# A change to a kernel

A Trainium2 kernel in raw Bass. Each change is traced through the code before it is run; then its result is given, and at the end why.

## The inputs

From the reference program:

~~~python
D_MODEL = 1024
BATCH = 1
SEQ = 256
DEPTH = 2
HEAD_DIM = 64
N_Q_A = 16
N_KV_A = 2
GROUP_A = N_Q_A // N_KV_A
WINDOW = 128
BLOCK = 128
N_H_B = 16
ROT_DIM = HEAD_DIM // 4
ROPE_THETA = 500000.0
D_FF = -(-8 * D_MODEL // (3 * 256)) * 256
N_MIXERS = 2
N_A = (DEPTH + 1) // 2
N_B = DEPTH // 2
QKV_A = (N_Q_A + 2 * N_KV_A) * HEAD_DIM
QKV_B = 3 * N_H_B * HEAD_DIM
EPS = 1e-6
DEPTH_2 = 1
D_MIX = D_MODEL
D_A = D_MIX // 2
D_B = D_MIX - D_A
N_HEADS_A = 8
HEAD_DIM_A = D_A // N_HEADS_A
N_GROUPS_B = 8
GROUP_DIM_B = D_B // N_GROUPS_B
CHUNK = 128
CONV_WIDTH = 31
D_IN = 2 * D_A + 2 * D_B
D_FF_2 = -(-8 * D_MODEL // (3 * 256)) * 256
N_MOD = 6
_drawn_inputs = setup_inputs
def setup_inputs(seed=0):
    out = dict(first_inputs(seed))
    for name, value in second_inputs(seed + 1).items():
        if name != "x":
            out[name + "_2"] = value
    return out
def setup_inputs(seed=0):
    import zlib
    import numpy as np
    out = dict(_drawn_inputs(seed))
    spreads = {}
    factors = {'ada_b': 3.793,
     'norm1_g': 4.121,
     'q_norm_a': 8.0,
     'k_norm_a': 8.0,
     'sinks_a': 6.178,
     'b_in_2': 6.057,
     'a_ln_g_2': 18.811,
     'a_ln_b_2': 43.473,
     'b_conv_b_2': 4.953,
     'b_gn_g_2': 7.866,
     'b_gn_b_2': 40.211,
     'out_norm_a_g_2': 3.547,
     'out_norm_b_g_2': 2.994,
     'a_spatial_b_2': 4.201,
     'norm2_g_2': 4.137,
     'ada_f_b_2': 2.717}
    for name, (base, spread) in spreads.items():
        noise = np.random.default_rng([zlib.crc32(name.encode()), seed]).standard_normal(out[name].shape)
        drawn = base * np.exp(spread * noise) if base else spread * noise
        out[name] = __import__('jax').numpy.asarray(drawn.astype(out[name].dtype))
    for name, factor in factors.items():
        out[name] = (out[name] * factor).astype(out[name].dtype)
    return out
~~~

## The kernel

This version passes the check below. Parts that the changes do not touch are left out, as marked.

~~~python
from contextlib import ExitStack
import numpy as np
import concourse.bass as bass
from concourse import mybir
F32 = mybir.dt.float32
F32R = mybir.dt.float32r
BF16 = mybir.dt.bfloat16
I32 = mybir.dt.int32
ALU = mybir.AluOpType
ACT = mybir.ActivationFunctionType
AX_X = mybir.AxisListType.X
P = 128
D = 1024
T = 256
KT = D // P
HD = 64
# ... lines 17 to 25 left out
ROT = HD // 4
SCALE = HD ** -0.5
# ... lines 28 to 30 left out
BANKS = [("qkv_a", 2), ("wo_a", 2), ("gu0", 11), ("dn0", 3), ("qkv_b", 6), ("wo_b", 2), ("gu1", 11),
# ... lines 32 to 39 left out
U0 = starts(UNITS)
BD = starts(BANKS)
GU_BLOCKS = [(11, range(6)), (24, range(6)), (35, range(5))]
DN_BLOCKS = [17, 30, None]
# ... lines 44 to 54 left out
ROWS = [("ada_b", 96), ("ada_b_2", 48), ("ada_f_b", 16), ("norm2_g", 16), ("norm1_g_2", 8),
# ... lines 56 to 58 left out
COL = starts(ROWS)
N_ROWS = sum(n for _, n in ROWS)
# ... lines 61 to 88 left out
    half = ROT // 2
    rot = np.zeros((P, P), np.float32)
    for base in (0, HD):
# ... lines 92 to 101 left out
    for base in (0, HD):
# ... lines 103 to 125 left out
def build(nc, a, out):
    ctx = ExitStack()
    with ctx:
        def sb(name, shape, dt=F32, stack=ctx):
            return stack.enter_context(nc.sbuf_tensor(name, shape, dt))
        def ps(name, shape):
            return ctx.enter_context(nc.psum_tensor(name, shape, F32))
        def sem(name):
            return ctx.enter_context(nc.semaphore(name))
        RAW = sb("RAW", [P, 4, 2048])
        WH = sb("WH", [P, 4, 2048], F32R)
        WL = sb("WL", [P, 4, 2048], F32R)
        ADA = sb("ADA", [P, 2, 4, 512])
        ACC = sb("ACC", [P, 2, 512])
        X = sb("X", [P, KT, T])
        XH = sb("XH", [P, KT, T], F32R)
        XL = sb("XL", [P, KT, T], F32R)
        TMP = sb("TMP", [P, KT, T])
        CONST = sb("CONST", [P, K_W])
        VC = sb("VC", [P, N_ROWS])
        MOD = sb("MOD", [P, 160])
        COND = sb("COND", [P, 2 * KT])
        PART = sb("PART", [P, 16 * (40 - FOLDED)])
        COEF = sb("COEF", [P, KT])
# ... lines 150 to 155 stand in the diff
        s1 = ExitStack()
        with s1:
# ... lines 158 to 168 left out
            QA = sb("QA", [P, 9, T], F32, s1)
# ... lines 170 to 174 left out
            QRS = sb("QRS", [P, 3, 16], F32, s1)
            QN = sb("QN", [P, 4, T], F32, s1)
# ... lines 177 to 179 left out
            SM = sb("SM", [P, 2, 6, 4], F32, s1)
            RS_SUM = sb("RS_SUM", [P, 2, 4], F32, s1)
        s2 = ExitStack()
        with s2:
            QB = sb("QB", [P, KT, T], F32, s2)
# ... lines 185 to 193 left out
        with s3:
            WSP = sb("WSP", [P, 8, P], F32, s3)
            TRIL = sb("TRIL", [P, P], F32, s3)
            WT = sb("WT", [P, 8, P], F32, s3)
            BSB = sb("BSB", [P, 4, P], F32, s3)
# ... lines 199 to 201 left out
            SG = sb("SG", [P, 4, T], F32, s3)
            Y0 = sb("Y0", [P, 4, CONV - 1 + T], F32, s3)
            CV = sb("CV", [P, 4, T], F32, s3)
            UG = sb("UG", [P, 4, T], F32, s3)
            VX = sb("VX", [P, 2, DA], F32, s3)
            VN = sb("VN", [P, 2, DA], F32, s3)
# ... lines 208 to 213 stand in the diff
            OUT = sb("OUT", [P, 2, D], F32, s4)
        MH = sb("MH", [P, FT, T], F32R)
        ML = sb("ML", [P, FT, T], F32R)
# ... lines 217 to 219 left out
        M = ps("M", [P, 8, T])
        AUX = ps("AUX", [P, 8, T])
# ... lines 222 to 227 stand in the diff
            return CONST[:, K0[name]:K0[name] + n]
        def cc(i):
            return CONST[:, K0["cols"] + i:K0["cols"] + i + 1]
        def vc(name, i, n=1):
            return VC[:, COL[name] + i:COL[name] + i + n]
        def mod(layer, chunk, i, n=1):
            at = layer * 48 + chunk * 8 + i
            return MOD[:, at:at + n]
        IDENT, ROTM, BLK, ONES, TNEG, ONEG = (kc(n) for n in ("ident", "rot", "blk", "ones", "tneg", "oneg"))
        XTOK = TMP[:, :, :].rearrange("p (m a) t -> p m (a t)", m=2)
        landed = [sem(f"landed{i}") for i in range(4)]
        h_ready, l_ready, w_used, bank_done = sem("h_ready"), sem("l_ready"), sem("w_used"), sem("bank_done")
        a_landed = [sem(f"a_landed{i}") for i in range(2)]
        early_landed = [[sem(f"early_landed{i}_{h}") for h in range(2)] for i in range(len(EARLY))]
        a_chain, acc_red, mod_ready, acc_turned, part_ready = (sem(n) for n in ("a_chain", "acc_red", "mod_ready", "acc_turned", "part_ready"))
# ... lines 243 to 248 stand in the diff
        c_turned, cond_ready, rows_turned, vc_ready, x_turned = (sem(n) for n in ("c_turned", "cond_ready", "rows_turned", "vc_ready", "x_turned"))
        masks_ready, ang_v, ang_s, trig_ready, sink_ready, gain_ready = (
            sem(n) for n in ("masks_ready", "ang_v", "ang_s", "trig_ready", "sink_ready", "gain_ready"))
        qa_sq, qa_gain, qa_ssq, qa_std, qa_rs, qa_spread, qa_n, qa_rot, qa_c, qa_t2, qa_q, ks_t, ks_ready, v_turn, v_turned, va_ready = (
            sem(n) for n in ("qa_sq", "qa_gain", "qa_ssq", "qa_std", "qa_rs", "qa_spread", "qa_n", "qa_rot", "qa_c", "qa_t2", "qa_q", "ks_t", "ks_ready", "v_turn", "v_turned", "va_ready"))
        sa_s, sa_m, sa_mr, sa_nm, sa_d, sa_p, sa_e, sa_t, sa_r, sa_pn, sa_tr, sa_ptc, sa_o = (
            sem(n) for n in ("sa_s", "sa_m", "sa_mr", "sa_nm", "sa_d", "sa_p", "sa_e", "sa_t", "sa_r", "sa_pn", "sa_tr", "sa_ptc", "sa_o"))
        qb_ev, sb_z, sb_zp, sb_az, sb_ex, sb_ln, sb_sp, sb_e, sb_a, sb_o = (
            sem(n) for n in ("qb_ev", "sb_z", "sb_zp", "sb_az", "sb_ex", "sb_ln", "sb_sp", "sb_e", "sb_a", "sb_o"))
        mx_in, mx_tril, mx_wt_t, mx_wt, mx_pad, mx_sg, mx_y0, cv_c, dg_ready, dg_used, cv_ready, ug_ready = (
# ... lines 259 to 270 left out
        down_src = [kp(a["w_down"][0]), kp(a["w_down"][1]), kp(a["w_ffn_out_2"][0])]
        qkv_a_src, wo_a_src = kp(a["wqkv_a"][0]), kp(a["wo_a"][0])
# ... lines 273 to 278 stand in the diff
            return 32 * ((base + k) // 4 + 1) + 32 * i
        def acc_slot(b):
# ... lines 281 to 338 left out
            def feed_forward(layer):
                base, (b0, steps) = U0[f"gu{layer}"], GU_BLOCKS[layer]
                def step(i, before, first):
                    b = b0 + before
                    for k in range(4):
                        load_gate_up(layer, base + 4 * before, k, i * 512 + (512 * before + 256 * (k // 2)), i)
                        if k % 2 == 1:
                            col = i * 512 + 512 * (first % 12 + b - first)
                            ada_load(ada_src[first // 12], col, b, i, (k // 2,))
                step(0, 0, b0)
                before = 0 if layer == 2 else 1
                with sp.Fori(1 - before, 5 - before) as i:
                    step(i, before, b0 + 1)
                for k in range(2):
                    load_gate_up(layer, base + 20, k, 5 * 512)
                base, b0 = U0[f"dn{layer}"], DN_BLOCKS[layer]
                for k in range(2):
                    load_down(layer, base, k, 2 * k)
                if 5 in steps:
                    ada_block(GU_BLOCKS[layer][0] + 5)
                with sp.Fori(0, 2) as i:
                    for k in range(2, 6):
                        load_down(layer, base, k, i * 8 + 2 * k, i)
                        if k % 2 == 1 and b0 is not None:
                            b = b0 + k // 4
                            ada_load(ada_src[b // 12], i * 1024 + 512 * (b % 12), b, i * 2)
                load_down(layer, base, 10, 20)
# ... lines 366 to 409 left out
        def _(pool):
# ... lines 411 to 415 left out
            def square_sum(n):
# ... lines 417 to 419 left out
                pool.tensor_tensor(SQS[:, :], TMP[:, 0, :], TMP[:, 1, :], ALU.add).then_inc(sq_sum, 1)
                for j in range(2, 4):
                    pool.wait_ge(sq_ready, KT * n + j + 1)
                    pool.wait_ge(sq_sum, 3 * n + j - 1)
                    pool.tensor_tensor(SQS[:, :], SQS[:, :], TMP[:, j, :], ALU.add).then_inc(sq_sum, 1)
            for n in range(5):
                square_sum(n)
            pool.wait_ge(w_used, U0["w_in"])
            pool.dma_start(WSP[:, :, :], a["a_spatial_w_2"][0].rearrange("h t s -> t h s")).then_inc(mx_in, 16)
            pool.dma_start(TRIL[:, :], a["tril"]).then_inc(mx_in, 16)
            for e in range(2):
                pool.dma_start(BSB[HD * e:HD * e + HD, :, :],
                               a["a_spatial_b_2"][0].rearrange("(j e) t -> e j t", e=2)[e].partition_broadcast(HD)).then_inc(mx_in, 16)
            pool.dma_start(LNG[:, :], a["a_ln_g_2"][0].partition_broadcast(P)).then_inc(mx_in, 16)
            pool.dma_start(LNB[:, :], a["a_ln_b_2"][0].partition_broadcast(P)).then_inc(mx_in, 16)
            pool.dma_start(BV[:, :], a["b_in_2"][0, DA:2 * DA].partition_broadcast(P)).then_inc(mx_in, 16)
# ... lines 436 to 438 left out
        def _(act):
            act.dma_start(CONST[:, :], a["kept"]).then_inc(const_in, 16)
            act.dma_start(POSI[:, :], a["positions"][0].partition_broadcast(P)).then_inc(pos_in, 16)
            def high(base, k, i=0):
                s = slot(base, k)
                act.wait_ge(landed[s], landed_by(base, k, i))
                if base + k >= 4:
                    act.wait_ge(w_used, base + k - 3 + 4 * i)
                act.activation(WH[:, s, :], RAW[:, s, :], ACT.Copy).then_inc(h_ready, 1)
            def wait_tile(stage, group, n, last_unit):
                if n < 2:
# ... lines 450 to 464 stand in the diff
                    if n == 6:
# ... lines 466 to 471 stand in the diff
                    for n in range(2):
                        act.wait_ge(bank_done, i * 2 + td + g + 1)
                        act.activation(TMP[:, 2 * g + n, :], M[:, 4 * g + n, :], ACT.Silu).then_inc(silu_ready, 1)
                def product_highs(i, g):
                    for n in range(2):
                        act.wait_ge(midf_ready, i * 4 + m0 + 2 * g + n + 1)
# ... lines 478 to 488 stand in the diff
                    product_highs(i - 1, 0)
                    high(base, 2, i)
                    gates(i - 1, 1)
                    high(base, 3, i)
                    product_highs(i - 1, 1)
# ... lines 494 to 563 left out
            def sa_exp(b):
# ... lines 565 to 567 left out
                for e in range(2):
                    for blk, lo, hi in ((0, 0, P), (1, P, 3 * P)):
                        root = 4 * (b % 4) + 2 * blk + e
                        act.activation(PR[:, b % 2, e, lo:hi], MB[:, 2 - 2 * (b % 2) + e, lo:hi], ACT.Exp,
                                       scale=QRS[:, 1 + b // 4, root:root + 1],
                                       bias=SM[:, b % 2, 1, 2 * e + blk:2 * e + blk + 1],
# ... lines 574 to 576 left out
            def sa_divide(b):
                act.wait_ge(sa_r, b + 1)
                p = b % 2
                for e in range(2):
                    for blk, lo, hi in ((0, 0, P), (1, P, 3 * P)):
                        act.activation(PR[:, p, e, lo:hi], PR[:, p, e, lo:hi], ACT.Copy,
                                       scale=SM[:, p, 5, 2 * e + blk:2 * e + blk + 1]).then_inc(sa_pn, 1)
# ... lines 584 to 586 left out
            for b in range(8):
# ... lines 588 to 597 left out
                act.activation(XH[:, b, :], AUX[:, 4, :], ACT.Copy).then_inc(hh_ready, 1)
                if b in (1, 3, 5):
                    high(U0["wo_a"], (b + 1) // 2)
            feed_forward(0)
            base = U0["qkv_b"]
            def qb_copy(g):
# ... lines 604 to 609 stand in the diff
                else:
                    for m in range(2):
                        if m == 0:
                            act.wait_ge(bank_done, BD["qkv_b"] + g + 1)
                        else:
                            act.wait_ge(w_used, base + 2 * g + 2)
# ... lines 616 to 622 left out
            def sb_weights(h):
# ... lines 624 to 626 left out
                act.activation(AB[:, h % 2, :], AB4[:, 1 + h % 2, 0:384], ACT.Exp).then_inc(sb_a, 1)
            def sb_high(t):
                act.wait_ge(sb_o, 2 * t + 2)
# ... lines 630 to 639 stand in the diff
            high(base, 6)
            high(base, 7)
# ... lines 642 to 660 left out
            sb_high(7)
            feed_forward(1)
# ... lines 663 to 685 stand in the diff
                for q in range(DIAGS):
                    act.wait_ge(dg_used, i * DIAGS + (q - DIAGS + 1))
                    diagonal(i * 2 + q // 4, q)
# ... lines 689 to 713 left out
                wait_tile("w_in", 3, j, base + 7)
# ... lines 715 to 737 left out
        def _(dve):
            GAINS = [("norm1_g", 0), ("norm2_g", 0), ("norm1_g", 8), ("norm2_g", 8), ("norm1_g_2", 0),
                     ("norm2_g_2", 0), ("norm_f_g", 0)]
            def low(base, k, i=0):
                s = slot(base, k)
                dve.wait_ge(h_ready, base + k + 1 + 4 * i)
                dve.tensor_tensor(WL[:, s, :], RAW[:, s, :], WH[:, s, :], ALU.subtract).then_inc(l_ready, 1)
            def ada_sum(b, second, i=0, rows=range(KT)):
                for kt in rows:
                    w = EARLY[b if b < len(EARLY) else 0][:, kt, :]
                    scale = COND[:, KT * second + kt:KT * second + kt + 1]
                    if b < len(EARLY):
                        if kt % 4 == 0:
                            dve.wait_ge(early_landed[b][kt // 4], 16)
                    elif kt % 4 == 0:
                        dve.wait_ge(a_landed[kt // 4], 16 * (b + 1 - len(EARLY)) + 16 * i)
                    acc = ACC[:, acc_slot(b), :]
                    if kt == 0 and b > FOLDED:
                        dve.wait_ge(acc_turned, b - FOLDED + i)
                    elif kt == 0 and b >= len(EARLY):
                        dve.wait_ge(acc_red, b)
                    elif kt == 0 and b >= 2:
                        dve.wait_ge(acc_red, b - 1)
                    if kt == 0:
                        dve.tensor_scalar(acc, w, scale, None, ALU.mult).then_inc(a_chain, 1)
                    else:
                        dve.wait_ge(a_chain, 8 * b + kt + 8 * i)
                        dve.scalar_tensor_tensor(out=acc, in0=w, scalar=scale, in1=acc,
                                                 op0=ALU.mult, op1=ALU.add).then_inc(a_chain, 1)
                    if kt == KT - 1 and b >= FOLDED:
                        ada_part(b, i)
# ... lines 769 to 784 left out
            def wait_tile(stage, group, n, last_unit):
                if n < 2:
                    dve.wait_ge(bank_done, BD[stage] + group + 1)
                else:
                    dve.wait_ge(w_used, last_unit + 1)
            def add_tile(layer, chunk, j, mods):
                if j == 0:
# ... lines 792 to 798 stand in the diff
                if n == 1:
                    dve.wait_ge(vc_ready, ROW_TILES)
# ... lines 801 to 820 stand in the diff
                second = int(layer >= 1)
                def products(i, g):
                    for n in range(2):
                        m = i * 4 + (m0 + 2 * g + n)
                        dve.wait_ge(silu_ready, m + 1)
                        dve.wait_ge(w_used, i * 4 + U0[f"gu{layer}"] + 2 * g + 2)
                        dve.tensor_tensor(TMP[:, 4 + 2 * g + n, :], TMP[:, 2 * g + n, :], M[:, 4 * g + 2 + n, :],
                                          ALU.mult).then_inc(midf_ready, 1)
                def product_lows(i, g):
                    for n in range(2):
                        m = i * 4 + (2 * g + n)
                        dve.wait_ge(midh_ready, m + m0 + 1)
# ... lines 833 to 845 stand in the diff
                    ada_sum(b0, second, i, rows=range(0, 4))
                    product_lows(i - 1, 0)
                    low(base, 2, i)
                    products(i - 1, 1)
# ... lines 850 to 866 left out
                b0 = DN_BLOCKS[layer]
                with dve.Fori(0, 2) as i:
                    low(base, 2, i)
                    low(base, 3, i)
                    if b0 is not None:
                        ada_sum(b0, layer, i * 2)
                    low(base, 4, i)
                    low(base, 5, i)
                    if b0 is not None:
                        ada_sum(b0 + 1, layer, i * 2)
# ... lines 877 to 893 stand in the diff
            A0, A1, A2, A3 = (ANG[:, q, :] for q in range(4))
            dve.tensor_copy(A3, POSI[:, :]).then_inc(ang_v, 1)
            dve.wait_ge(ang_v, 1)
            dve.tensor_scalar(A0, A3, cc(C_INVF), None, ALU.mult).then_inc(ang_v, 1)
# ... lines 898 to 1010 left out
            for b in range(8):
# ... lines 1012 to 1019 left out
                half = KT // 2 * (b % 2)
# ... lines 1021 to 1023 left out
                    low(U0["wo_a"], (b + 1) // 2)
            ada_bias(9)
# ... lines 1026 to 1031 stand in the diff
            def sb_abs(h):
                z = AB4[:, 1 + h % 2, 0:384]
# ... lines 1034 to 1038 left out
                dve.scalar_tensor_tensor(out=AZ[:, h % 3, :], in0=ZP[:, h % 3, :], scalar=-2.0, in1=z,
                                         op0=ALU.mult, op1=ALU.add).then_inc(sb_az, 1)
            def sb_plus(h):
                dve.wait_ge(sb_ln, h + 1)
                if h >= 3:
# ... lines 1044 to 1054 stand in the diff
            low(base, 6)
            low(base, 7)
# ... lines 1057 to 1060 left out
            for h in range(16):
# ... lines 1062 to 1067 left out
                if h < 8:
                    ada_sum(22 + h // 4, 0, rows=range(2 * (h % 4), 2 * (h % 4) + 2))
                if h % 2 == 0 and h >= 2:
                    attn_low(4, (h - 2) // 2)
                if h + 2 < 16:
# ... lines 1073 to 1086 stand in the diff
            low(base, 4)
            low(base, 5)
            for j in range(4):
                dve.wait_ge(mx_sg, j + 1)
                wait_tile("w_in", 1, j, base + 3)
                dve.scalar_tensor_tensor(out=Y0[:, j, CONV - 1:], in0=M[:, 4 + j, :], scalar=vc("b_in_2", 8 + j), in1=SG[:, j, :],
                                         op0=ALU.add, op1=ALU.mult).then_inc(mx_y0, 1)
# ... lines 1094 to 1163 left out
            for j in range(4):
                dve.wait_ge(sp_done, j // 2 + 1)
                bias = BSB[:, j, :].unsqueeze(1).to_broadcast([P, 2, P])
# ... lines 1167 to 1174 left out
            for n in range(4):
                if n < 2:
                    dve.wait_ge(bank_done, BD["w_out"] + 1)
# ... lines 1178 to 1184 stand in the diff
        def _(pe):
            def three(out_ap, wh, wl, xh, xl, start, stop):
                pe.matmul(out_ap, wh, xh, start=start, stop=False, skip_group_check=True)
                pe.matmul(out_ap, wh, xl, start=False, stop=False, skip_group_check=True)
                return pe.matmul(out_ap, wl, xh, start=False, stop=stop, skip_group_check=True)
            def unit(base, k, i, taus, kts, x_of, first, last, by_rows=None, between=None):
# ... lines 1191 to 1193 left out
                if by_rows is not None and not last:
                    for q, kt in enumerate(kts):
                        xh, xl = x_of(kt)
                        pe.wait_ge(hh_ready, KT * by_rows + kt + 1)
                        for n, (tau, col) in enumerate(taus):
                            cols = slice(q * width + col, q * width + col + P)
                            pe.matmul(M[:, tau, :], WH[:, s, cols], xh, start=first and q == 0 and tau % 2 == 0, stop=False,
                                      skip_group_check=True)
                            pe.matmul(M[:, tau, :], WL[:, s, cols], xh, start=False, stop=False, skip_group_check=True)
                        pe.wait_ge(xin_ready, KT * by_rows + kt + 1)
                        for n, (tau, col) in enumerate(taus):
                            cols = slice(q * width + col, q * width + col + P)
# ... lines 1206 to 1211 left out
                for at, (q, n) in enumerate(pairs):
# ... lines 1213 to 1216 left out
                    cols = slice(q * width + col, q * width + col + P)
# ... lines 1218 to 1220 left out
                    if at == len(pairs) - 1:
                        mm.then_inc(w_used, 1)
                    elif ends and tau % 2 == 1:
                        mm.then_inc(bank_done, 1)
                    if between is not None and q == len(kts) - 1 and n < len(taus) - 1:
# ... lines 1226 to 1239 stand in the diff
                row = 2048 // len(kts)
                for m in range(2):
                    for q, kt in enumerate(kts):
                        rows = slice(m * P, m * P + P)
# ... lines 1244 to 1262 left out
            def ada_reduce(b):
# ... lines 1264 to 1266 left out
                for j in range(4):
                    mm = pe.matmul(AUX[:, 6, j:j + 1], ACC[:, acc_slot(b), j * P:(j + 1) * P], cc(C_ONE), start=True, stop=True)
                mm.then_inc(acc_red, 1)
            def mean_square(n, j):
                pe.wait_ge(sq_ready, KT * n + j + 1)
# ... lines 1272 to 1288 stand in the diff
                    mm = pe.matmul(sums[:, n * m:n * m + n], squares[:, m * P:(m + 1) * P], columns,
                                   start=first and m == 0, stop=last, skip_group_check=True)
                return mm
            def spread(out_ap, columns, at, step=1):
                for m in range(2):
                    col = columns[:, at + step * m:at + step * m + 1]
                    mm = pe.matmul(out_ap[:, m * P:(m + 1) * P], col.to_broadcast([P, out_ap.shape[0]]), IDENT,
                                   start=True, stop=True, skip_group_check=True)
                return mm
# ... lines 1298 to 1306 stand in the diff
                        group(base, g, g, i)
                fold_reduce(3 * layer)
                pe.wait_ge(midf_ready, m0 + 18)
                group(base, 10, 0)
                base = U0[f"dn{layer}"]
                def hidden(kt):
                    return MH[:, kt, :], ML[:, kt, :]
                def hidden_at(i, k):
                    def rows(kt):
                        at = bass.ds((i * 8 + kt) * T, T)
                        return MHF[:, at], MLF[:, at]
                    return rows
                pe.wait_ge(midf_ready, m0 + 20)
                pe.wait_ge(mid_ready, m0 + 18)
                down_unit(base, 0, hidden, [4, 5, 6, 7, 0, 1, 2, 3], m0 + 22, True, False)
                down_unit(base, 1, hidden, range(8), None, False, False)
                pe.wait_ge(mid_ready, m0 + 22)
                with pe.Fori(0, 2) as i:
                    for k in range(2, 6):
                        down_unit(base, k, hidden_at(i, k), range(8), None, False, False, i)
                fold_reduce(3 * layer + 1)
                down_unit(base, 10, hidden, range(8), None, False, True)
            def down_unit(base, k, x_of, order, set0_free, first, ending, i=0):
                s = slot(base, k)
                pe.wait_ge(l_ready, base + k + 1 + 4 * i)
                for at, n in enumerate(order):
                    if set0_free is not None and n == 0:
                        pe.wait_ge(midf_ready, set0_free)
                    for q in range(2):
                        xh, xl = x_of(2 * k + q)
                        cols = slice(q * D + n * P, q * D + n * P + P)
# ... lines 1338 to 1518 left out
            def value_rows(k, st, kts, m, half, first, last):
# ... lines 1520 to 1522 left out
                rows = slice(m * P, m * P + P)
# ... lines 1524 to 1534 left out
            def project(c):
# ... lines 1536 to 1539 left out
                if c == 8:
                    pe.wait_ge(qb_ev, 10)
                if c == 16:
                    pe.wait_ge(qb_ev, 14)
                if k < 10:
# ... lines 1545 to 1553 stand in the diff
            pe.wait_ge(qb_ev, 8)
            sb_scores(0)
# ... lines 1556 to 1590 left out
            last_rows = [[(4 * st + n, n * P) for n in range(4)] for st in range(2)]
            unit(U0["wo_b"], 2, 0, last_rows[0], range(4, 8), heads, False, True, by_rows=4)
# ... lines 1593 to 1605 stand in the diff
            pe.wait_ge(mx_y0, 4)
            def two_taps(i, k0, first, last):
                for q in range(DIAGS):
                    j, k = q % 4, q // 4
                    pe.wait_ge(dg_ready, i * DIAGS + (4 * k0 + q + 1))
                    rows = Y0[:, j, bass.ds(i * 2 + (k0 + k), T)] if not isinstance(i, int) else Y0[:, j, k0 + k:k0 + k + T]
                    pe.matmul(AUX[:, j, :], WSP[:, q, :], rows, start=first and k == 0 and j % 2 == 0, stop=last and k == 1,
                              skip_group_check=True).then_inc(dg_used, 1)
# ... lines 1614 to 1630 left out
            taus = [(4 + n, n * P) for n in range(4)]
# ... lines 1632 to 1701 left out
~~~

## The check

Each version is built for the chip and then run in the instruction-level simulator with its race detector on. The run must end, and the outputs must be finite and agree with the reference within bounds. A version can fail by a data race, a semaphore race, a deadlock, NaN or inf, wrong values, a read of memory that it has not written, or a refusal by the build. The simulator fills memory that was never written with NaN and refuses most reads of bytes that still belong to an earlier tile.

## Change 1, to the kernel above

~~~diff
--- before.py
+++ after.py
@@ -150,6 +150,8 @@
         STD = sb("STD", [P, 2])
         RSTD = sb("RSTD", [P, 2])
         SQS = sb("SQS", [P, T])
+        RB = sb("RB", [P, T])
+        BI = sb("BI", [P, 4])
         IDB = sb("IDB", [P, P], BF16)
         MASKA = sb("MASKA", [P, 3 * P], BF16)
         MASKB = sb("MASKB", [P, P], BF16)
@@ -208,6 +210,11 @@
             VST = sb("VST", [P, 2, 8], F32, s3)
             GSTD = sb("GSTD", [P, 16], F32, s3)
             GRS = sb("GRS", [P, 16], F32, s3)
+        s5 = ExitStack()
+        with s5:
+            GAP = sb("GAP", [P, 5376], F32, s5)
+            UH = sb("UH", [P, KT, T + 2], F32R, s5)
+            UL = sb("UL", [P, KT, T + 2], F32R, s5)
         s4 = ExitStack()
         with s4:
             XO = sb("XO", [P, KT, T], F32, s4)
@@ -222,6 +229,8 @@
         MB = M[:, :, :].rearrange("p (b h) t -> p b (h t)", h=2)
         AB4 = AUX[:, :, :].rearrange("p (b h) t -> p b (h t)", h=2)
         ADP = AUX[:, 6, 0:16]
+        FIRST = [AB4[:, 1, 0:T + 2], AB4[:, 2, 0:T + 2], MB[:, 0, 0:T + 2], MB[:, 1, 0:T + 2]]
+        FIRST_BIAS = [AB4[:, 1:3, T], MB[:, 0:2, T]]
         ON_SUMS = [M[:, 1, 0:2], AUX[:, 5, 32:34]]
         ON_SPREAD = [M[:, 0, :], AUX[:, 4, :]]
         def kc(name, n=P):
@@ -243,6 +252,7 @@
         x_ready, sq_ready, sq_sum, ssq_ready, std_ready = (sem(n) for n in ("x_ready", "sq_ready", "sq_sum", "ssq_ready", "std_ready"))
         rstd_ready, rstd_spread, coef_ready, t_ready = (sem(n) for n in ("rstd_ready", "rstd_spread", "coef_ready", "t_ready"))
         hh_ready, xin_ready = sem("hh_ready"), sem("xin_ready")
+        uh_ready, ul_ready, rb_ready, bi_ready, first_scaled = (sem(n) for n in ("uh_ready", "ul_ready", "rb_ready", "bi_ready", "first_scaled"))
         silu_ready, midf_ready, midh_ready, mid_ready = (sem(n) for n in ("silu_ready", "midf_ready", "midh_ready", "mid_ready"))
         crows_in, const_in, early_rows_in, late_rows_in, x_in, pos_in, misc_in = (
             sem(n) for n in ("crows_in", "const_in", "early_rows_in", "late_rows_in", "x_in", "pos_in", "misc_in"))
@@ -273,6 +283,8 @@
         qkv_b_src, wo_b_src = kp(a["wqkv_b"][0]), kp(a["wo_b"][0])
         in_src, out_src = kp(a["w_in_2"][0]), kp(a["w_out_2"][0])
         IN_COLS = [3 * DA, 2 * DA, DA, 0]
+        def unscaled(n, j):
+            return (KT + 1) * (n - 1) + j + 2
         def slot(base, k):
             return (base + k) % 4
         def landed_by(base, k, i):
@@ -450,15 +462,26 @@
                     act.wait_ge(bank_done, BD[stage] + group + 1)
                 else:
                     act.wait_ge(w_used, last_unit + 1)
-            def norm(n, before=None):
+            def norm(n, base=None, before=None):
                 act.preload_act_table(ACT.Sqrt)
+                if base is not None:
+                    act.wait_ge(coef_ready, n + 1)
+                    shifts = mod(n // 2, 3 * (n % 2), 0, KT).unsqueeze(2).to_broadcast([P, KT, 2])
+                    act.activation(UH[:, :, T:T + 2], shifts, ACT.Copy).then_inc(uh_ready, 1)
                 for j in range(KT):
                     act.wait_ge(x_ready, KT * n + j + 1)
+                    if base is not None:
+                        act.activation(UH[:, j, 0:T], X[:, j, :], ACT.Copy, scale=COEF[:, j:j + 1]).then_inc(uh_ready, 1)
                     act.activation(TMP[:, j, :], X[:, j, :], ACT.Square).then_inc(sq_ready, 1)
+                if base is not None:
+                    high(base, 2)
                 act.wait_ge(ssq_ready, n + 1)
                 act.activation(STD[:, :], AUX[:, 0, 0:2], ACT.Sqrt, bias=cc(C_EPS)).then_inc(std_ready, 1)
                 if before is not None:
                     before()
+                if base is not None:
+                    act.wait_ge(rstd_spread, n + 1)
+                    act.activation(RB[:, :], AUX[:, 1, :], ACT.Copy).then_inc(rb_ready, 1)
                 for j in range(KT):
                     act.wait_ge(t_ready, KT * n + j + 1)
                     shift = mod(n // 2, 3 * (n % 2), j)
@@ -466,6 +489,8 @@
                         act.activation(XO[:, j, :], TMP[:, j, :], ACT.Identity, bias=shift).then_inc(xo_ready, 1)
                     else:
                         act.activation(XH[:, j, :], TMP[:, j, :], ACT.Identity, bias=shift).then_inc(hh_ready, 1)
+                    if base is not None and j == 3:
+                        high(base, 3)
             def feed_forward(layer):
                 base, m0, td = U0[f"gu{layer}"], FT * layer, BD[f"gu{layer}"]
                 def gates(i, g):
@@ -478,11 +503,20 @@
                         act.activation(MHF[:, bass.ds((i * 4 + 2 * g + n) * T, T)], TMP[:, 4 + 2 * g + n, :], ACT.Copy).then_inc(midh_ready, 1)
                 high(base, 0)
                 high(base, 1)
-                norm(2 * layer + 1)
+                norm(2 * layer + 1, base)
                 act.preload_act_table(ACT.Silu)
-                high(base, 2)
-                high(base, 3)
-                with act.Fori(1, 5) as i:
+                high(base, 0, 1)
+                high(base, 1, 1)
+                act.wait_ge(bi_ready, 4 * layer + 2)
+                for n in range(2):
+                    act.wait_ge(first_scaled, 12 * layer + n + 1)
+                    act.activation(TMP[:, n, :], TMP[:, 6 + n, :], ACT.Silu, bias=BI[:, n:n + 1]).then_inc(silu_ready, 1)
+                product_highs(0, 0)
+                high(base, 2, 1)
+                gates(0, 1)
+                high(base, 3, 1)
+                product_highs(0, 1)
+                with act.Fori(2, 5) as i:
                     high(base, 0, i)
                     high(base, 1, i)
                     gates(i - 1, 0)
@@ -604,6 +638,11 @@
                 if g % 3 < 2:
                     dst, at = (QB, KB)[g % 3], 4 * (g // 3)
                     for n in range(4):
+                        if g == 0:
+                            act.wait_ge(bi_ready, 4)
+                            act.wait_ge(first_scaled, 5 + n)
+                            act.activation(QB[:, n, :], QB[:, n, :], ACT.Identity, scale=SCALE, bias=BI[:, n:n + 1]).then_inc(qb_ev, 1)
+                            continue
                         wait_tile("qkv_b", g, n, base + 2 * g + 1)
                         act.activation(dst[:, at + n, :], M[:, 4 * (g % 2) + n, :], ACT.Copy,
                                        scale=SCALE if g % 3 == 0 else 1.0).then_inc(qb_ev, 1)
@@ -630,10 +669,8 @@
                 act.activation((OH if t < 4 else XH)[:, t, :], AUX[:, 0, :], ACT.Copy).then_inc(hh_ready, 1)
             high(base, 0)
             high(base, 1)
-            norm(2)
+            norm(2, base)
             act.preload_act_table_set("natural_log_exp_and_others")
-            high(base, 2)
-            high(base, 3)
             high(base, 4)
             high(base, 5)
             qb_copy(0)
@@ -663,23 +700,22 @@
             base = U0["w_in"]
             high(base, 0)
             high(base, 1)
-            norm(4)
-            high(base, 2)
-            high(base, 3)
+            norm(4, base)
             act.preload_act_table(ACT.Sigmoid)
+            def diagonal(k, slot_, i=0):
+                w = COL["b_conv_w_2"] + slot_ % 4
+                act.activation(WSP[:, slot_, :], IDENT, ACT.Copy, scale=VC[:, bass.ds(k * 4 + w, 1)]).then_inc(dg_ready, 1)
+            high(base, 4)
+            for j in range(4):
+                act.wait_ge(bi_ready, 8)
+                act.wait_ge(first_scaled, 17 + j)
+                act.activation(SG[:, j, :], SG[:, j, :], ACT.Sigmoid, bias=BI[:, j:j + 1]).then_inc(mx_sg, 1)
+            high(base, 5)
             act.wait_ge(mx_wt_t, 1)
             for q in range(2):
                 act.activation(WT[:, 4 * q:4 * q + 4, :], AB4[:, q, :].rearrange("p (h t) -> p h t", h=4), ACT.Copy).then_inc(mx_wt, 1)
-            def diagonal(k, slot_, i=0):
-                w = COL["b_conv_w_2"] + slot_ % 4
-                act.activation(WSP[:, slot_, :], IDENT, ACT.Copy, scale=VC[:, bass.ds(k * 4 + w, 1)]).then_inc(dg_ready, 1)
             for q in range(DIAGS):
                 diagonal(q // 4, q)
-            high(base, 4)
-            high(base, 5)
-            for j in range(4):
-                wait_tile("w_in", 0, j, base + 1)
-                act.activation(SG[:, j, :], M[:, j, :], ACT.Sigmoid, bias=vc("b_in_2", 12 + j)).then_inc(mx_sg, 1)
             high(base, 6)
             high(base, 7)
             with act.Fori(1, PE_TAPS // 2) as i:
@@ -792,7 +828,7 @@
                     dve.wait_ge(mod_ready, mods)
                 dve.scalar_tensor_tensor(out=X[:, j, :], in0=M[:, j, :], scalar=mod(layer, chunk, j), in1=X[:, j, :],
                                          op0=ALU.mult, op1=ALU.add).then_inc(x_ready, 1)
-            def norm(n):
+            def coefficients(n):
                 dve.wait_ge(mod_ready, MODS_BY_NORM[n])
                 if n > 0:
                     dve.wait_ge(t_ready, KT * n)
@@ -801,20 +837,49 @@
                 name, at = GAINS[n]
                 dve.scalar_tensor_tensor(out=COEF[:, :], in0=mod(n // 2, 3 * (n % 2) + 1, 0, KT), scalar=1.0,
                                          in1=vc(name, at, KT), op0=ALU.add, op1=ALU.mult).then_inc(coef_ready, 1)
+            def shift_low(n):
+                shifts = mod(n // 2, 3 * (n % 2), 0, KT).unsqueeze(2).to_broadcast([P, KT, 2])
+                dve.wait_ge(uh_ready, unscaled(n, -1))
+                dve.tensor_tensor(UL[:, :, T:T + 2], shifts, UH[:, :, T:T + 2], ALU.subtract).then_inc(ul_ready, 1)
+            def unscaled_low(n, j):
+                if j == 0:
+                    shift_low(n)
+                    dve.wait_ge(coef_ready, n + 1)
+                dve.wait_ge(uh_ready, unscaled(n, j))
+                dve.scalar_tensor_tensor(out=UL[:, j, 0:T], in0=X[:, j, :], scalar=COEF[:, j:j + 1], in1=UH[:, j, 0:T],
+                                         op0=ALU.mult, op1=ALU.subtract).then_inc(ul_ready, 1)
+            def scaled(n, j, rows):
+                dve.scalar_tensor_tensor(out=TMP[:, j, :], in0=X[:, j, :], scalar=COEF[:, j:j + 1], in1=rows,
+                                         op0=ALU.mult, op1=ALU.mult).then_inc(t_ready, 1)
+            def scaled_low(n, fill, q):
+                dve.wait_ge(hh_ready, KT * fill + q + 1)
+                dve.scalar_tensor_tensor(out=XL[:, q, :], in0=TMP[:, q, :], scalar=mod(n // 2, 3 * (n % 2), q),
+                                         in1=XH[:, q, :], op0=ALU.add, op1=ALU.subtract).then_inc(xin_ready, 1)
+            def root(n):
                 dve.wait_ge(std_ready, n + 1)
                 dve.reciprocal(RSTD[:, :], STD[:, :]).then_inc(rstd_ready, 1)
+            def norm(n):
+                coefficients(n)
+                root(n)
                 dve.wait_ge(coef_ready, n + 1)
                 dve.wait_ge(rstd_spread, n + 1)
-                fill = 3 * (n // 2) + 2 * (n % 2)
                 for j in range(KT + 2):
                     if j < KT:
-                        dve.scalar_tensor_tensor(out=TMP[:, j, :], in0=X[:, j, :], scalar=COEF[:, j:j + 1], in1=AUX[:, 1, :],
-                                                 op0=ALU.mult, op1=ALU.mult).then_inc(t_ready, 1)
+                        scaled(n, j, AUX[:, 1, :])
                     if j >= 2 and n < 6:
-                        q = j - 2
-                        dve.wait_ge(hh_ready, KT * fill + q + 1)
-                        dve.scalar_tensor_tensor(out=XL[:, q, :], in0=TMP[:, q, :], scalar=mod(n // 2, 3 * (n % 2), q),
-                                                 in1=XH[:, q, :], op0=ALU.add, op1=ALU.subtract).then_inc(xin_ready, 1)
+                        scaled_low(n, 0, j - 2)
+            def late_norm(n, base):
+                fill = 3 * (n // 2) + 2 * (n % 2)
+                low(base, 1)
+                root(n)
+                dve.wait_ge(rb_ready, n)
+                for half in range(2):
+                    for j in range(4 * half, 4 * half + 6):
+                        if j < 4 * half + 4:
+                            scaled(n, j, RB[:, :])
+                        if j >= 4 * half + 2:
+                            scaled_low(n, fill, j - 2)
+                    low(base, 2 + half)
             def feed_forward(layer, before):
                 base, m0 = U0[f"gu{layer}"], FT * layer
                 b0, steps = GU_BLOCKS[layer]
@@ -833,13 +898,35 @@
                         at = bass.ds(m * T, T)
                         dve.tensor_tensor(MLF[:, at], TMP[:, 4 + 2 * g + n, :], MHF[:, at], ALU.subtract).then_inc(mid_ready, 1)
                 low(base, 0)
-                low(base, 1)
                 before()
-                norm(2 * layer + 1)
-                low(base, 2)
-                low(base, 3)
+                late_norm(2 * layer + 1, base)
+                td = BD[f"gu{layer}"]
+                dve.wait_ge(bank_done, td + 1)
+                dve.tensor_copy(BI[:, 0:2], FIRST_BIAS[0]).then_inc(bi_ready, 1)
+                dve.wait_ge(xin_ready, KT * (3 * layer + 2) + KT)
+                for n in range(2):
+                    dve.tensor_tensor(TMP[:, 6 + n, :], FIRST[n][:, 0:T], RB[:, :], ALU.mult).then_inc(first_scaled, 1)
+                dve.wait_ge(w_used, base + 2)
+                dve.tensor_copy(BI[:, 2:4], FIRST_BIAS[1]).then_inc(bi_ready, 1)
+                for n in range(2):
+                    dve.tensor_tensor(TMP[:, 2 + n, :], FIRST[2 + n][:, 0:T], RB[:, :], ALU.mult).then_inc(first_scaled, 1)
+                low(base, 0, 1)
+                low(base, 1, 1)
+                dve.wait_ge(bi_ready, 4 * layer + 2)
+                for n in range(2):
+                    dve.wait_ge(silu_ready, m0 + n + 1)
+                    dve.wait_ge(first_scaled, 12 * layer + 3 + n)
+                    dve.scalar_tensor_tensor(out=TMP[:, 4 + n, :], in0=TMP[:, 2 + n, :], scalar=BI[:, 2 + n:3 + n], in1=TMP[:, n, :],
+                                             op0=ALU.add, op1=ALU.mult).then_inc(midf_ready, 1)
                 ada_sum(b0, int(b0 >= 24))
-                with dve.Fori(1, 5) as i:
+                product_lows(0, 0)
+                low(base, 2, 1)
+                products(0, 1)
+                ada_sum(b0, second, 1, rows=range(0, 4))
+                low(base, 3, 1)
+                product_lows(0, 1)
+                ada_sum(b0, second, 1, rows=range(4, 8))
+                with dve.Fori(2, 5) as i:
                     low(base, 0, i)
                     low(base, 1, i)
                     products(i - 1, 0)
@@ -877,17 +964,31 @@
                 low(base, 10)
                 fold_bias(3 * layer + 1)
             def add_down(layer):
+                if layer < 2:
+                    coefficients(2 * layer + 2)
                 for j in range(KT):
                     if j < KT - 2:
                         dve.wait_ge(bank_done, BD[f"dn{layer}"] + j // 2 + 1)
                     else:
                         dve.wait_ge(w_used, U0[f"dn{layer}"] + 11)
                     add_tile(layer, 5, j, MODS_BY_DOWN[layer])
+                    if layer < 2 and j % 2 == 1 and j >= 3:
+                        unscaled_low(2 * layer + 2, j - 3)
+                        unscaled_low(2 * layer + 2, j - 2)
+                if layer < 2:
+                    unscaled_low(2 * layer + 2, 6)
+                    unscaled_low(2 * layer + 2, 7)
             def add_out(stage, layer, g):
                 last = U0[stage] + (2 + g if stage == "wo_b" else 2 * g + 1)
                 for n in range(4):
                     wait_tile(stage, g, n, last)
                     add_tile(layer, 2, 4 * g + n, MODS_BY_OUT[layer])
+                    if g == 1 and n == 1:
+                        for j in range(4):
+                            unscaled_low(2 * layer + 1, j)
+                if g == 1:
+                    for j in range(4, 8):
+                        unscaled_low(2 * layer + 1, j)
             dve.wait_ge(const_in, 16)
             dve.tensor_copy(IDB[:, :], IDENT).then_inc(masks_ready, 1)
             dve.wait_ge(pos_in, 16)
@@ -1026,6 +1127,7 @@
             ada_sum(10, 0)
             add_out("wo_a", 0, 0)
             def before_ffn_a():
+                coefficients(1)
                 add_out("wo_a", 0, 1)
             feed_forward(0, before_ffn_a)
             base = U0["qkv_b"]
@@ -1044,11 +1146,14 @@
                     dve.wait_ge(sb_e, h - 2)
                 dve.tensor_tensor(SP[:, h % 3, :], ZP[:, h % 3, :], AZ[:, h % 3, :], ALU.add).then_inc(sb_sp, 1)
             low(base, 0)
-            low(base, 1)
             add_down(0)
-            norm(2)
-            low(base, 2)
-            low(base, 3)
+            late_norm(2, base)
+            dve.wait_ge(bank_done, BD["qkv_b"] + 1)
+            dve.wait_ge(w_used, base + 2)
+            for q in range(2):
+                dve.tensor_scalar(BI[:, 2 * q:2 * q + 2], FIRST_BIAS[q], SCALE, None, ALU.mult).then_inc(bi_ready, 1)
+            for n in range(4):
+                dve.tensor_tensor(QB[:, n, :], FIRST[n][:, 0:T], RB[:, :], ALU.mult).then_inc(first_scaled, 1)
             ada_sum(21, 0)
             low(base, 4)
             low(base, 5)
@@ -1073,14 +1178,20 @@
                     sb_abs(h + 2)
             attn_low(4, 7)
             add_out("wo_b", 1, 0)
-            feed_forward(1, lambda: add_out("wo_b", 1, 1))
+            def before_ffn_b():
+                coefficients(3)
+                add_out("wo_b", 1, 1)
+            feed_forward(1, before_ffn_b)
             base = U0["w_in"]
             low(base, 0)
-            low(base, 1)
             add_down(1)
-            norm(4)
-            low(base, 2)
-            low(base, 3)
+            late_norm(4, base)
+            dve.wait_ge(bank_done, BD["w_in"] + 1)
+            dve.wait_ge(w_used, base + 2)
+            for q in range(2):
+                dve.tensor_tensor(BI[:, 2 * q:2 * q + 2], FIRST_BIAS[q], vc("b_in_2", 12 + 2 * q, 2), ALU.add).then_inc(bi_ready, 1)
+            for n in range(4):
+                dve.tensor_tensor(SG[:, n, :], FIRST[n][:, 0:T], RB[:, :], ALU.mult).then_inc(first_scaled, 1)
             dve.wait_ge(mx_in, 112)
             dve.tensor_tensor(WSP[:, :, :], WSP[:, :, :], TRIL[:, :].unsqueeze(1).to_broadcast([P, 8, P]), ALU.mult).then_inc(mx_tril, 1)
             dve.memset(Y0[:, :, 0:CONV - 1], 0.0).then_inc(mx_pad, 1)
@@ -1178,7 +1289,10 @@
                 else:
                     dve.wait_ge(w_used, U0["w_out"] + 3)
                 add_tile(2, 2, n, MODS_BY_OUT[2])
-            feed_forward(2, lambda: add_out("w_out", 2, 1))
+            def before_ffn_mix():
+                coefficients(5)
+                add_out("w_out", 2, 1)
+            feed_forward(2, before_ffn_mix)
             add_down(2)
             norm(6)
         @block.tensor
@@ -1226,14 +1340,34 @@
                         between[n]()
             def operand(kt):
                 return XH[:, kt, :], XL[:, kt, :]
-            def group(base, g, st, i=0, fill=None, middle=None, between=None):
+            def group(base, g, st, i=0, fill=None):
                 taus = [(4 * st + n, n * P) for n in range(4)]
                 unit(base, 2 * g, i, taus, range(0, 4), operand, True, False, fill)
-                if fill is not None:
-                    pe.wait_ge(xin_ready, KT * fill + KT)
-                if middle is not None:
-                    middle()
-                unit(base, 2 * g + 1, i, taus, range(4, 8), operand, False, True, between=between)
+                unit(base, 2 * g + 1, i, taus, range(4, 8), operand, False, True, fill)
+            def first_group(base, n):
+                for kt in range(KT):
+                    s = slot(base, kt // 4)
+                    if kt % 4 == 0:
+                        pe.wait_ge(l_ready, base + kt // 4 + 1)
+                    if kt == 0:
+                        pe.wait_ge(x_ready, KT * n + 4)
+                    pe.wait_ge(uh_ready, unscaled(n, kt))
+                    for m in range(4):
+                        cols = slice(kt % 4 * 512 + m * P, kt % 4 * 512 + m * P + P)
+                        pe.matmul(FIRST[m], WH[:, s, cols], UH[:, kt, :], start=kt == 0, stop=False, skip_group_check=True)
+                        pe.matmul(FIRST[m], WL[:, s, cols], UH[:, kt, :], start=False, stop=False, skip_group_check=True)
+                    pe.wait_ge(ul_ready, unscaled(n, kt))
+                    for m in range(4):
+                        cols = slice(kt % 4 * 512 + m * P, kt % 4 * 512 + m * P + P)
+                        mm = pe.matmul(FIRST[m], WH[:, s, cols], UL[:, kt, :], start=False, stop=kt == KT - 1, skip_group_check=True)
+                        if kt == KT - 1 and m == 1:
+                            mm.then_inc(bank_done, 1)
+                    if kt % 4 == 3:
+                        mm.then_inc(w_used, 1)
+                    if kt == 1:
+                        norm_sums(n)
+                    if kt == 2:
+                        norm_spread(n)
             def values(base, k, kts, col, width, outs, first, last):
                 s = slot(base, k)
                 pe.wait_ge(l_ready, base + k + 1)
@@ -1272,17 +1406,21 @@
                 mm = token_means(AUX[:, 0, 0:2], TMP[:, j, :], ONES[:, 0:1], j == 4, j == KT - 1)
                 if j == KT - 1:
                     mm.then_inc(ssq_ready, 1)
-            def norm(n, blocks=()):
+            def norm_sums(n):
                 for j in range(4, 6):
                     mean_square(n, j)
                 pe.wait_ge(sq_sum, 3 * n + 3)
                 token_means(AUX[:, 0, 0:2], SQS, ONES[:, 0:1], False, False)
                 for j in range(6, KT):
                     mean_square(n, j)
+            def norm_spread(n):
+                pe.wait_ge(rstd_ready, n + 1)
+                spread(AUX[:, 1, :], RSTD, 0).then_inc(rstd_spread, 1)
+            def norm(n, blocks=()):
+                norm_sums(n)
                 for b in blocks:
                     ada_reduce(b)
-                pe.wait_ge(rstd_ready, n + 1)
-                spread(AUX[:, 1, :], RSTD, 0).then_inc(rstd_spread, 1)
+                norm_spread(n)
             def token_means(sums, squares, columns, first, last):
                 n = columns.shape[1]
                 for m in range(2):
@@ -1298,9 +1436,8 @@
             def feed_forward(layer):
                 base, m0 = U0[f"gu{layer}"], FT * layer
                 b0, steps = GU_BLOCKS[layer]
-                norm(2 * layer + 1)
-                group(base, 0, 0, 0, 3 * layer + 2)
-                group(base, 1, 1)
+                first_group(base, 2 * layer + 1)
+                group(base, 1, 1, 0, 3 * layer + 2)
                 with pe.Fori(1, 5) as i:
                     for g in range(2):
                         pe.wait_ge(midf_ready, i * 4 + m0 + 2 * g - 2)
@@ -1545,9 +1682,8 @@
                     tiles_of(k, 1 if k < 8 else 0, kts, at, lower, not lower)
                 else:
                     value_rows(k, 1, kts, at // 2, at % 2, lower, not lower)
-            norm(2)
-            group(base, 0, 0, 0, 3)
-            group(base, 1, 1)
+            first_group(base, 2)
+            group(base, 1, 1, 0, 3)
             pe.wait_ge(qb_ev, 4)
             outs = [(MB[:, m, :], True) for m in range(2)]
             values(base, 4, range(0, 4), 0, 512, outs, True, False)
@@ -1593,13 +1729,13 @@
             unit(U0["wo_b"], 3, 0, last_rows[1], range(4, 8), heads, False, True)
             feed_forward(1)
             base = U0["w_in"]
-            norm(4)
-            group(base, 0, 0, 0, 6)
+            first_group(base, 4)
+            group(base, 1, 1, 0, 6)
             pe.wait_ge(mx_tril, 1)
+            pe.wait_ge(mx_sg, 4)
             for h in range(8):
                 mm = pe.transpose(AB4[:, h // 4, (h % 4) * P:(h % 4) * P + P], WSP[:, h, :], IDENT)
             mm.then_inc(mx_wt_t, 1)
-            group(base, 1, 1)
             fold_reduce(5)
             pe.wait_ge(mx_wt, 2)
             pe.wait_ge(mx_pad, 1)
~~~

### Trace

1. The hunks in order.
- New SBUF: RB [P,256], BI [P,4]. Overlay stack s5 holds GAP (5376 floats), UH and UL [P,8,258].
- FIRST is AUX banks 1 and 2 and M banks 0 and 1, columns 0:258. FIRST_BIAS is column 256 of those.
- New semaphores: uh_ready, ul_ready, rb_ready, bi_ready, first_scaled. New index `unscaled`.
- ScalarE `norm` writes UH and RB and takes over high(base,2) and high(base,3). `feed_forward` peels trip 1. `qb_copy(0)` and the w_in sigmoid read scaled tiles with BI.
- VectorE `norm` is split into coefficients, unscaled_low, root and late_norm. `feed_forward` peels trip 1. `add_down` and `add_out` call unscaled_low. qkv_b and w_in get scaling loops.
- TensorE `group` loses two arguments, `first_group` is new, and the norm sums and spread move inside it. The transposes move after group 1 and wait for mx_sg.

2. Overlay. UH starts at byte 5376*4 = 21504 and takes 8*258*4 = 8256, so it ends at 29760; UL ends at 38016. In s3, taking the left-out LNG, LNB and BV as 2048 bytes each, WSP through BV take 16896. SG follows to 20992, and Y0 crosses UH. Can the Y0 memset hit UH while TensorE reads it? It follows `dve.wait_ge(w_used, base + 2)`, which first_group's last matmul meets. XO and OUT in s4 end at 16384. No clash is visible there.

3. uh_ready and ul_ready. Each norm 1 to 5 adds one shift copy and eight rows, nine in all. `unscaled(n, j)` is 9(n-1)+j+2: for n=1, j=-1 it is 1, and for j=7 it is 9; for n=2, j=0 it is 11. These match the increments, and DVE's order (shift, then rows) agrees. rb_ready gains one per late norm, and `dve.wait_ge(rb_ready, n)` counts 1 to 5. It closes.

4. Weight order. ScalarE issues high 0 and 1, then 2 and 3 inside norm, then 0 and 1 at i=1. VectorE issues low 0, low 1 in late_norm, low 2 after rows 0-3, low 3 after rows 4-7. Can first_group and late_norm block each other? TensorE at kt=2 needs rstd_ready, from `root`, which within late_norm follows only low(base,1) and std_ready. std_ready needs the sums issued at kt=1. high(base,2) asks w_used for base-1, already reached. high(base,3) follows row 3's activation and asks for base, also reached. No cycle here.

5. PSUM. first_group starts M banks 0 and 1 after `pe.wait_ge(x_ready, KT * n + 4)`, so tiles 0-3 have been read. Tiles 4-7 lie in banks 2 and 3. AUX bank 0 keeps the sums and the spread, apart from FIRST in AUX banks 1 and 2. Each FIRST tile has its own bank, so a `start` clears no other group's bits, as the Trainium skill's PSUM page describes the zero region. The bank_done at m==1 of kt 7 follows both AUX tiles' last matmuls, and matmuls complete in order.

6. Peeled feed-forward, layer 0. VectorE raises bi_ready to 1 and first_scaled to 1, 2, then bi_ready to 2 and first_scaled to 3, 4. ScalarE asks bi_ready 2 and first_scaled 1, 2. VectorE asks silu_ready 1, 2 and first_scaled 3, 4. All are met. TMP rows 6, 7 and 2, 3 are free by `dve.wait_ge(xin_ready, KT * (3 * layer + 2) + KT)`. TensorE's trip i=1 waits for midf_ready m0+2 before reusing M banks 0 and 1.

7. qkv_b. VectorE's two `BI` writes bring bi_ready to 4. `for n in range(4)` over QB brings first_scaled from 4 to 8. ScalarE asks bi_ready 4 and `act.wait_ge(first_scaled, 5 + n)`, that is 5 to 8. Met.

8. Feed-forward, layer 1. What does first_scaled reach here? The semaphore is new in this change, so only added lines can increment it: two loops of two in feed_forward, four in qkv_b, four in w_in. Layer 1 begins at 8, and its two loops give 9, 10, 11, 12. ScalarE asks `act.wait_ge(first_scaled, 12 * layer + n + 1)`, which for layer 1, n=0 is 13. The next increment after 12 is in w_in's scaling loop on VectorE, which comes after feed_forward(1).

9. Can VectorE get there? After its four scalings and low(base,0,1), low(base,1,1) it stops at `dve.wait_ge(silu_ready, m0 + n + 1)`. That increment is ScalarE's Silu, behind the wait for 13. Even past that it would ask first_scaled for 12+3 = 15. So ScalarE waits on a later VectorE instruction and VectorE waits on ScalarE. TensorE then stalls at `midf_ready` in its Fori. bi_ready, by contrast, asks 4*1+2 = 6 and gets 6, in line with its two increments per section.

10. Later places. w_in asks `17 + j` where the count would be 13 to 16, the same mismatch. The `group` with a fill on its last unit relies on left-out lines of `unit`; an existing call already uses `by_rows` with last=True.

11. The layer-1 wait lies on every schedule: 12 increments can exist and 13 are asked. Nothing printed before it shows a race or a bad operand. The forecast is a hang in feed_forward(1), with ScalarE and VectorE waiting on each other.

Verdict before the run: it deadlocks (chance of passing: 3 in 100).

### Result

The version failed with a data race.

~~~text
RaceCondition: Single-core race (core 0)
WRITE(UH) without proper synchronization with prior op READ(MH) which is PE instruction #2267, but this WRITE is only synchronized with PE instructions through #2251.
Prior Instruction I-7028 :  PE Matmult out=[dt.float32@M_set+1024:[[2048, 128], [1, 256]]] in=[dt.float32r@MH_set+5376:[[5632, 128], [1, 256]], dt.float32r@WH_set+3584:[[8192, 128], [1, 128]]] start_tensor_calc=False stop_tensor_calc=False tile_size=(128, 128) tile_position=(0, 0) 
Current Instruction I-1533 : ACT Activation wait:S[x_ready]>=17 out=[dt.float32r@UH_set:[[2064, 128], [1, 256]]] in=[dt.float32@X_set:[[2048, 128], [1, 256]], 0, dt.float32@COEF_set:[[8, 128], [1, 1]], 0] func=ActivationFunctionType.Copy  update:S[uh_ready]++1
~~~

## Trying a fix

The message sets ACT's norm 2 write of UH row 0 (x_ready 17) against PE #2267, which reads MH element 5376. Once the overlay stacks close, MH starts at the base they share, with 22*256 = 5632 floats. `GAP` holds 5376, 21 tiles, so UH row 0 lies on MH tile 21. `down_unit(base, 10, ...)` reads that tile for all eight outputs, while x_ready 17 needs only the first bank. The added `GAP` line set this off. A repair must put UH past MH. With 5632, UH and UL cover ML up to tile 16, and `high(base, 1)` has already waited for w_used base-2, down units 0 to 8, which read tiles 0 to 17. A later wait would give up the early start. Steps 8 to 10 also hold: first_scaled gains 8 per layer, so the factor 12 and w_in's 17 must become 8 and 13.

~~~diff
--- before.py
+++ after.py
@@ -213,5 +213,5 @@
         s5 = ExitStack()
         with s5:
-            GAP = sb("GAP", [P, 5376], F32, s5)
+            GAP = sb("GAP", [P, 5632], F32, s5)
             UH = sb("UH", [P, KT, T + 2], F32R, s5)
             UL = sb("UL", [P, KT, T + 2], F32R, s5)
@@ -510,5 +510,5 @@
                 act.wait_ge(bi_ready, 4 * layer + 2)
                 for n in range(2):
-                    act.wait_ge(first_scaled, 12 * layer + n + 1)
+                    act.wait_ge(first_scaled, 8 * layer + n + 1)
                     act.activation(TMP[:, n, :], TMP[:, 6 + n, :], ACT.Silu, bias=BI[:, n:n + 1]).then_inc(silu_ready, 1)
                 product_highs(0, 0)
@@ -709,5 +709,5 @@
             for j in range(4):
                 act.wait_ge(bi_ready, 8)
-                act.wait_ge(first_scaled, 17 + j)
+                act.wait_ge(first_scaled, 13 + j)
                 act.activation(SG[:, j, :], SG[:, j, :], ACT.Sigmoid, bias=BI[:, j:j + 1]).then_inc(mx_sg, 1)
             high(base, 5)
@@ -916,5 +916,5 @@
                 for n in range(2):
                     dve.wait_ge(silu_ready, m0 + n + 1)
-                    dve.wait_ge(first_scaled, 12 * layer + 3 + n)
+                    dve.wait_ge(first_scaled, 8 * layer + 3 + n)
                     dve.scalar_tensor_tensor(out=TMP[:, 4 + n, :], in0=TMP[:, 2 + n, :], scalar=BI[:, 2 + n:3 + n], in1=TMP[:, n, :],
                                              op0=ALU.add, op1=ALU.mult).then_inc(midf_ready, 1)
~~~

UH now starts where MH ends, at byte 22528, and UL ends at 39040, inside the 45056 bytes of MH and ML, so the space total stays. The waits on first_scaled ask 1-4, 5-8, 9-12, 13-16 and 17-20, which matches the increments. The risk is in the overlays: UL reaches 1024 bytes further over tensors of s1, s2 and s3 whose last uses are partly left out. A fault in layer 1 or later could also have been hidden. Chance of passing: 77 in 100.

The patched version passed the check.

The run confirms both mends: the race is gone and the waits on `first_scaled` are met, though no run tested them apart, and the patched version was not run on a chip. The patch cures the fault by placement, adds no wait, and keeps the early `UH` writes beside the last down unit. It takes no further SBUF: `UL` ends 1024 bytes later, still on `ML`. With `UH` and `UL` now wholly on `ML`, in norms 2 and 4 the `w_used` wait in `high(base, 1)` covers the reads of the tiles they share. The sentence that a repair must put `UH` past `MH` was too strict: what is needed is that no row of `UH` or `UL` lies on bytes whose last use the waits before its write leave uncovered, and a later wait would meet that too.

## Why change 1 failed

A row may be overwritten only after its last reader; the rule comes from the code and the message. Before the change, norms 2 and 4 wrote their rows only to `TMP`, `XH` and `XL`, which share no bytes with `MH`. On a chip nothing orders the write after the reads either, so harm is likely: tiles would take `X` times `COEF`, not yet normalised, for hidden values. For the second fault, a wait may ask only for a count that can be reached by increments that do not themselves depend on that wait.

The trace in hindsight. Step 2 went wrong. It computed that `UH` starts at byte 21504, compared it only with `s3` and `s4`, and ended "No clash is visible there." It left out `MH = sb("MH", [P, FT, T], F32R)`, printed after the stacks close. With `D_FF` at 2816, `FT` is 22, and `MH` runs to byte 22528. Step 11's "Nothing printed before it shows a race" is false: `norm(2, base)` comes before `feed_forward(1)`.

The count in steps 8 and 9 holds: 12 increments exist where 13 are asked. That hang was not run, because the race stopped the simulator first. The patched version does not have it: it uses `8 * layer`, and step 10's `17 + j` became `13 + j`.

To carry over. When a new buffer overlays a closed allocation stack, compare its element range with every tensor allocated there, later ones included. For each shared row, check that the waits before the write cover every earlier use, the last reader included, and not merely the first finished output tiles. Check likewise that later writes of the other tensors there wait for the last reader of the new buffer.
